# A change to a kernel

A Trainium2 kernel in raw Bass. Each change is traced through the code before it is run; then its result is given, and at the end why.

## The inputs

From the reference program:

~~~python
D_MODEL = 1024
BATCH = 1
SEQ = 512
DEPTH = 1
N_META = 16
CHUNK = 64
N_PAD = CHUNK - N_META
GLA_HEADS = 4
GLA_DK = 128
GLA_DV = 256
GLA_KEY = GLA_HEADS * GLA_DK
GLA_VAL = GLA_HEADS * GLA_DV
GATE_RANK = 16
GATE_TAU = 16.0
SSM_WIDTH = D_MODEL
SSM_GROUP = 16
SSM_GROUPS = SSM_WIDTH // SSM_GROUP
SSM_STATE = 64
D_FF = 4 * D_MODEL
EPS = 1e-6
Q_END = GLA_KEY
K_END = Q_END + GLA_KEY
V_END = K_END + GLA_VAL
R_END = V_END + GLA_VAL
A_END = R_END + GATE_RANK
U_END = A_END + SSM_WIDTH
G1_END = U_END + D_MODEL
IN_WIDTH = G1_END + D_MODEL
N_HEADS = 8
QK_NOPE_DIM = 64
QK_ROPE_DIM = 32
V_HEAD_DIM = 64
Q_LORA_RANK = 384
KV_LORA_RANK = 256
ROPE_BASE = 10000.0
Q_BLOCK = 128
QK_DIM = QK_NOPE_DIM + QK_ROPE_DIM
ATTN_WIDTH = N_HEADS * V_HEAD_DIM
CONV_CHANNELS = 512
CONV_KERNEL = 31
N_GROUPS = 4
EXPERTS_PER_GROUP = 8
TOP_K_IN_GROUP = 2
D_EXPERT = 128
IN_COLS = Q_LORA_RANK + KV_LORA_RANK + QK_ROPE_DIM + 2 * CONV_CHANNELS + 2 * D_MODEL
def setup_inputs(seed=0):
    out = dict(first_inputs(seed))
    for name, value in second_inputs(seed + 1).items():
        if name != "x":
            out[name + "_2"] = value
    return out
def setup_inputs(seed=0):
    import zlib
    import numpy as np
    out = dict(_drawn_inputs(seed))
    spreads = {}
    factors = {'a_re': 8.0,
     'b_re': 3.301,
     'b_im': 3.365,
     'c_re': 3.314,
     'c_im': 3.359,
     'b_glu': 4.515,
     'ada_b_2': 5.447,
     'norm1_g_2': 8.0,
     'norm2_g_2': 8.0,
     'q_norm_g_2': 8.0,
     'w_uq_2': 4.716,
     'kv_norm_g_2': 8.0,
     'conv_b_2': 8.0,
     'conv_ln_g_2': 8.0,
     'conv_ln_b_2': 8.0,
     'router_group_b_2': 8.0,
     'router_expert_b_2': 8.0,
     'final_norm_g_2': 2.754}
    for name, (base, spread) in spreads.items():
        noise = np.random.default_rng([zlib.crc32(name.encode()), seed]).standard_normal(out[name].shape)
        drawn = base * np.exp(spread * noise) if base else spread * noise
        out[name] = __import__('jax').numpy.asarray(drawn.astype(out[name].dtype))
    for name, factor in factors.items():
        out[name] = (out[name] * factor).astype(out[name].dtype)
    return out
~~~

## The kernel

This version passes the check below. Parts that the changes do not touch are left out, as marked.

~~~python
from contextlib import ExitStack
import math
import numpy as np
import concourse.bass as bass
from concourse import mybir
F32 = mybir.dt.float32
I32 = mybir.dt.int32
U32 = mybir.dt.uint32
F32R = mybir.dt.float32r
BF16 = mybir.dt.bfloat16
ALU = mybir.AluOpType
ACT = mybir.ActivationFunctionType
# ... lines 13 to 20 left out
PREP = 1152 + 576
# ... lines 22 to 54 left out
NB = 7
# ... lines 56 to 63 left out
ROW = 1024 + 8
# ... lines 65 to 79 left out
    def sig(self, *names):
        self.n += 1
        for name in names:
            self.table[name] = (self.sem, self.n)
        return self.sem, 1
    def own(self):
        return self.sem, self.n
    def end(self, *name):
        self.table[name] = (self.sem, self.n)
    def wait_ge(self, sem, value):
        if value > self.met.get(sem.name, 0):
            self.g.wait_ge(sem, value)
            self.met[sem.name] = value
class Banks:
    def __init__(self, banks):
        self.banks, self.place = banks, {}
# ... lines 96 to 100 left out
        before = self.tenant.get(i)
# ... lines 102 to 105 left out
    def close(self, *tile):
        self.open.discard(tile)
        i = self.place[tile]
        self.order.remove(i)
        self.order.append(i)
    def at(self, *tile):
        return self.banks[self.place[tile]][:, :]
def program(nc, W, wmoe, mcst, vecs, cst, xT, wal, wgu, bc, rw, posr, posc, xslot, yslot, prep, bbar, ushuf, yshuf, out):
    ctx = ExitStack()
    with ctx:
        MUL, ADD, SUB, MAX = ALU.mult, ALU.add, ALU.subtract, ALU.max
        def semaphore(name):
            return ctx.enter_context(nc.semaphore(name))
        pe_done, act_done, dve_done, pool_done = [semaphore(n) for n in ("pe_done", "act_done", "dve_done", "pool_done")]
        ring_landed = [semaphore(f"ring_landed{i}") for i in range(RING)]
        slot_landed = [semaphore(f"slot_landed{i}") for i in range(RING + 3)]
        block_landed = [semaphore(f"block_landed{i}") for i in range(2)]
        back_landed = [semaphore(f"back_landed{i}") for i in range(4)]
        x_landed = [semaphore(f"x_landed{i}") for i in range(4)]
# ... lines 125 to 130 stand in the diff
        us_landed = [semaphore(f"us_landed{i}") for i in range(2)]
        yb_landed = [semaphore(f"yb_landed{i}") for i in range(2)]
        bbar_stored, bbar_landed, own_landed = [semaphore(n) for n in ("bbar_stored", "bbar_landed", "own_landed")]
        iota_landed = semaphore("iota_landed")
        (vecs_landed, cst_landed, wal_landed, wgu_landed, bc_landed, pos_landed, route_landed, slots_cleared,
         rows_scattered, y_stored, out_stored) = [semaphore(n) for n in (
             "vecs_landed", "cst_landed", "wal_landed", "wgu_landed", "bc_landed", "pos_landed", "route_landed",
             "slots_cleared", "rows_scattered", "y_stored", "out_stored")]
# ... lines 139 to 141 left out
        def at(*name):
            if not counted:
                return values.get(name, (pe_done, 0))
            return values[name]
# ... lines 146 to 149 left out
        banks = Banks([ctx.enter_context(nc.psum_tensor(f"bank{i}", [128, 512], F32)) for i in range(8)])
# ... lines 151 to 157 left out
        def tile(name, at_, *dims, dt=F32):
            n = math.prod(dims)
            a = nc.alloc_sbuf_tensor_at(name, [128, n], dt, offset=base + 4 * at_)[:, :]
            if len(dims) == 2:
                a = a.rearrange("p (a b) -> p a b", b=dims[1])
            if len(dims) == 3:
                a = a.rearrange("p (a b c) -> p a b c", b=dims[1], c=dims[2])
            return a
# ... lines 166 to 168 left out
        def con(name):
            o, n = COFF[name]
            return ct[:, o:o + n]
        ident, ones, eps = con("ident"), con("ones"), con("eps")
# ... lines 173 to 178 left out
        zt = tile("zeros", 36376, ROW)
# ... lines 180 to 187 left out
        BC, EB, EA = tile("bc", 27600, 4, 512), tile("phasors", 33808, 9, 2, 32), tile("phasors8", 34384, 9, 2, 32)
        tP = tile("products_early", 29712, 1152)
# ... lines 190 to 195 stand in the diff
        BZ, BZ2 = BZ2[:, 0:1024].rearrange("p (q k m) -> p q k m", q=4, k=2), BZ2.rearrange("p (q x) -> p q x", q=4)
# ... lines 197 to 202 left out
        PK = [tile(f"weights_out{z}", 33808 + PREP * z, PREP) for z in range(2)]
        SZ = tile("mixed", 15552, 8, 512)
        sgz = [tile(f"sig_zs{z}", o, 512) for z, o in enumerate((19648, 34384, 36896, 36384))]
# ... lines 206 to 208 left out
        X, nrm, Z = tile("x", 4096, 8, 512), tile("norm_tmp", 8192, 4, 512), tile("z", 10240, 8, 512)
        rs, rs2 = nrm[:, 3, :], tile("ffn_scale", 36872, 512)
# ... lines 211 to 228 left out
        PB = [[tile(f"probs{z}{m}", o, 512) for m, o in enumerate(oo)]
              for z, oo in enumerate(((14336, 14848, 15360, 15872), (16384, 21112, 22648, 23160)))]
# ... lines 231 to 235 left out
        LT, L, HT = tile("logits_t", 10688, 512), tile("logits", 11200, 4, 36), tile("h_tokens", 11344, 4, ROW)
# ... lines 237 to 242 stand in the diff
        w3 = [tile(f"parts{z}", 22344 + 4096 * z, 2, 2048, dt=F32R) for z in range(2)]
        YS, PD = tile("block_out", 6160, 2, 512), tile("hidden", 7184, 2, 512)
        TH, TL = tile("hidden_high", 8208, 2, 256, dt=F32R), tile("hidden_low", 8720, 2, 256, dt=F32R)
        NS, NP, NG = RING + 3, 4, NB * 12
# ... lines 247 to 258 left out
        SET_OF = {c: (n, k) for n, cc in enumerate(SETS) for k, c in enumerate(cc)}
        def chunks(a):
            return a.rearrange("p (c t) -> p c t", t=64)
        def prepared(a, at_=0):
            d = a[:, 0:1152].rearrange("p (k x) -> p k x", k=2)
            e = a[:, 1152:PREP].rearrange("p (k q c) -> p k q c", k=2, q=4)
            return [d[:, k, :].rearrange("p (q j h) -> p q j h", q=4, j=9) for k in range(2)], e
        def by_token(k):
# ... lines 267 to 269 left out
        def b16(a):
            return a.unsqueeze(2).to_broadcast([128, 32, 16])
        def bc_(a, n):
            return a.unsqueeze(2).to_broadcast([128, 4, n])
        RO = {}
        _at = 0
# ... lines 276 to 282 stand in the diff
                _a = _a.rearrange("p (a b) -> p a b", b=_dims[1])
            if len(_dims) == 3:
                _a = _a.rearrange("p (a b c) -> p a b c", b=_dims[1], c=_dims[2])
            RO[_name] = _a
        LG, LE = L[:, :, 0:4], L[:, :, 4:36].rearrange("p m (g e) -> p m e g", g=4)
        ogf = RO["og"].rearrange("p m g -> p (m g)")
        def indexed(c):
            return bass.IndirectOffsetOnAxis(ap=IX[:, c:c + 1].bitcast(U32), axis=0)
        def tensor(g):
            p = Tally(g, pe_done, values)
            banks.begin()
            def fresh(*tile_):
                b, before = banks.take(*tile_)
                if before:
                    p.wait_ge(*at("free", *before))
                return b
            def mm(o, l, r, first, last_):
                return g.matmul(o, l, r, start=first, stop=last_, skip_group_check=True)
# ... lines 301 to 740 left out
            mm(b[:, 0:16], MCT[:, 0:128], ogf, True, True)
            mm(b[:, 16:32], ones, ogf, True, True).then_inc(*p.sig(("ranks",)))
# ... lines 743 to 750 left out
            def pick_block():
                p.wait_ge(*at("slot_hot"))
                p.wait_ge(*at("ht_out", 3))
                for hf in range(2):
                    b = fresh("xt", 0, hf)
                    for k in range(4):
                        for m in range(4):
                            c = slice(512 * hf + 128 * k, 512 * hf + 128 * k + 128)
# ... lines 759 to 764 stand in the diff
                    t = mm(b[:, 0:8], OH[:, m, :], HT[:, m, 1024:ROW], m == 0, m == 3)
                t.then_inc(*p.sig(("shares",)))
                banks.close("shares")
            def turn_block(n):
                for hf in range(2):
                    b = fresh("xt", n, hf)
                    p.wait_ge(block_landed[n % 2], 16 * ((n + 1) // 2))
                    for k in range(4):
                        t = g.transpose(b[:, 128 * k:128 * k + 128], XS[:, n % 2, 512 * hf + 128 * k:512 * hf + 128 * k + 128], ident)
# ... lines 774 to 794 left out
            def down(n, pr):
# ... lines 796 to 802 left out
                for hf in range(2):
                    b = banks.at("y", n, hf)
                    cols = slice(512 * hf, 512 * hf + 512)
# ... lines 806 to 812 left out
            for n in range(NB):
                for pr in range(4):
# ... lines 815 to 820 left out
                    if pr == 2 and n < NB - 1:
# ... lines 822 to 827 stand in the diff
                a.wait_ge(*landed(n))
                if ORDER[n] > 1:
                    a.wait_ge(*at("used", SPL[ORDER[n] - 2]))
                g.activation(wst[:, side(n), 0, :], ringt[:, n % RING, :], ACT.Copy).then_inc(*a.sig(("high", n)))
            def next_high(name, i):
                k = ORDER[UNIT[name, i]] + 1
                if k < len(SPL):
                    high(SPL[k])
            def copies(name, i, per, cuts, out_of, scale=None):
                for j in range(per * i, per * i + per):
                    for c in range(cuts):
                        a.wait_ge(*at(name, j, c))
                        b, o = banks.at(name, j, c), out_of(j, c)
                        if scale is None:
                            g.activation(o, b[:, 0:o.shape[1]], ACT.Copy).then_inc(*a.sig(("free", name, j, c), (name + "_out", j, c)))
                        else:
                            g.activation(o, b[:, 0:o.shape[1]], ACT.Copy, scale=scale).then_inc(*a.sig(("free", name, j, c), (name + "_out", j, c)))
# ... lines 845 to 852 left out
            def root_table():
                g.activation(small[:, 40:41], eps, ACT.Sqrt).then_inc(*a.sig())
            high(0)
            a.wait_ge(vecs_landed, 16)
            for k in range(8):
                a.wait_ge(x_landed[k // 2], 16)
                g.activation(xgh[:, k, :], HT0[:, k, :], ACT.Copy, scale=vec("g_mix_pre")[:, k:k + 1]).then_inc(*a.sig(("xg_high", k)))
# ... lines 860 to 863 left out
            root_table()
# ... lines 865 to 868 left out
            next_high("k", 1)
            a.wait_ge(*at("ms", "meta"))
            g.activation(rst[:, 0:16], banks.at("ms")[:, 16:32], ACT.Copy).then_inc(*a.sig(("free", "ms")))
            a.wait_ge(*at("ms", "scale"))
            g.activation(rst[:, 16:NT], banks.at("ms", "scale"), ACT.Copy).then_inc(*a.sig(("free", "ms", "scale"), ("rst",)))
            for k in range(8):
                a.wait_ge(*at("xn_value", k))
                g.activation(xnh[:, k, :], HT0[:, k, :], ACT.Copy).then_inc(*a.sig(("xn_high", k)))
            a.wait_ge(wal_landed, 16)
# ... lines 878 to 883 stand in the diff
            g.activation(rho8, mag, ACT.Exp, scale=8.0).then_inc(*a.sig(("rho8",)))
            g.activation(mag, mag, ACT.Exp).then_inc(*a.sig())
            g.activation(si, q1, ACT.Sin).then_inc(*a.sig())
# ... lines 887 to 893 stand in the diff
                    o = VV[:, m, 512 * half:512 * half + 512] if m < 4 else VM[0:16, 512 * half:512 * half + 512]
                    b = banks.at("v", half, m)
                    a.wait_ge(*at("v", half, m))
                    g.activation(o, b if m < 4 else b[0:16, :], ACT.Copy).then_inc(*a.sig(("free", "v", half, m), ("v_out", half, m)))
            v_out(0)
            for h in range(4):
                for z, (lo, hi) in enumerate(HALVES):
                    a.wait_ge(*at("gate", h, z))
                    g.activation(e1[:, h, lo:hi], banks.at("gate", h, z)[:, 0:hi - lo], ACT.Abs, bias=bg[:, h:h + 1]).then_inc(*a.sig(("gate_abs", h, z)))
            next_high("v", 2)
# ... lines 904 to 909 left out
            next_high("v", 3)
            v_out(1)
            def decays(h):
# ... lines 913 to 919 left out
                a.wait_ge(*at("out_decay", h))
# ... lines 921 to 926 stand in the diff
                for j in (2 * i, 2 * i + 1):
                    for c in range(2):
                        a.wait_ge(*at("u", j, c))
                        o = U[:, j, :, 33 * c:33 * c + 33].rearrange("p s c -> p c s")
                        g.activation(o, in_chunks(banks.at("u", j, c)[:, 0:264]), ACT.Copy).then_inc(*a.sig(("free", "u", j, c), ("u_out", j, c)))
                    a.wait_ge(*a.own())
                    g.dma_start(ushuf[j].rearrange("s p c -> p s c"), U[:, j, :, :]).then_inc(u_stored, 16)
            def gate_r(i):
                for j in (2 * i, 2 * i + 1):
# ... lines 936 to 943 left out
                    g.activation(rt[2 * z + 1], b, ACT.Copy).then_inc(*a.sig(("free", "r", j, 0), ("r_out", j)))
# ... lines 945 to 957 left out
            for h in range(4):
# ... lines 959 to 962 left out
                g.activation(kst, banks.at("kst", h).rearrange("p (a m) -> p a m", a=4), ACT.Copy).then_inc(*a.sig(("free", "kst", h)))
                a.wait_ge(*at("ksm", h))
                g.activation(ksm[0:16, :], banks.at("ksm", h)[0:16, 0:128], ACT.Copy).then_inc(*a.sig(("free", "ksm", h), ("k_meta", h)))
# ... lines 966 to 980 left out
            def spread(cb):
# ... lines 982 to 986 left out
                for k in range(2):
                    for e in range(2):
                        r = slice(64 * e, 64 * e + 64)
                        x = BB[r, k, 64 * cb:64 * cb + 64].rearrange("p (q h) -> p q h", q=4)
                        g.activation(BZ2[r, :, 128 * k + e:128 * k + e + 121:8], x, ACT.Copy, scale=1.0 - 2 * k).then_inc(*a.sig(("b_spread", cb)))
# ... lines 992 to 1293 left out
            def tokens(name, o, m):
                for hf in range(2):
                    a.wait_ge(*at(name, m, hf))
                    g.activation(o[:, m, 512 * hf:512 * hf + 512], banks.at(name, m, hf), ACT.Copy).then_inc(
# ... lines 1298 to 1306 left out
            g.activation(RO["eg"], RO["eg"], ACT.Exp).then_inc(*a.sig())
            g.activation(RO["exx"], RO["exx"], ACT.Exp).then_inc(*a.sig(("exps",)))
# ... lines 1309 to 1311 left out
            def part(c):
# ... lines 1313 to 1322 left out
                g.activation(parts[y][:, 0, :], slots[c % NS], ACT.Copy).then_inc(*a.sig(("part_high", c)))
            def turn_block(n):
                z = n % 2
                for hf in range(2):
# ... lines 1327 to 1329 left out
                    g.activation(XH[z][:, 4 * hf:4 * hf + 4, :], banks.at("xt", n, hf).rearrange("p (k m) -> p k m", k=4), ACT.Copy).then_inc(
                        *a.sig(("xt_high", n, hf)))
            def turn_hidden(n, pr):
# ... lines 1333 to 1335 left out
                g.activation(TH[:, pr % 2, :], banks.at("th", n, pr)[:, 0:256], ACT.Copy).then_inc(*a.sig(("th_high", n, pr)))
# ... lines 1337 to 1348 left out
            part(0)
# ... lines 1350 to 1355 stand in the diff
                    before = (n, pr - 1) if pr else (n - 1, 3)
# ... lines 1357 to 1361 left out
                        parts_for(PLACE[before[0], "dn", before[1]])
# ... lines 1363 to 1368 stand in the diff
                g.activation(XTK[:, m, :], HT[:, m, 0:1024], ACT.Square, accum_out=c).then_inc(*a.sig())
                a.wait_ge(*a.own())
                g.activation(c, c, ACT.Sqrt, scale=1.0 / 1024, bias=eps).then_inc(*a.sig(("y_root", m)))
        def low(t, g, n):
# ... lines 1373 to 1378 stand in the diff
                k = ORDER[UNIT[name, i]] + 1
                if k < len(SPL) and SPL[k] not in POOL_LOW:
                    low(v, g, SPL[k])
# ... lines 1382 to 1392 left out
            def k_out(j):
                for c, (lo, hi) in enumerate(HALVES):
# ... lines 1395 to 1398 left out
            for k in range(8):
                v.wait_ge(*at("xg_high", k))
                g.scalar_tensor_tensor(out=xgl[:, k, :], in0=HT0[:, k, :], scalar=vec("g_mix_pre")[:, k:k + 1], in1=xgh[:, k, :].bitcast(F32),
                                       op0=MUL, op1=SUB).then_inc(*v.sig(("xg", k)))
# ... lines 1403 to 1413 left out
            for k in range(9):
# ... lines 1415 to 1417 left out
                if k % 2:
                    v.wait_ge(*at("xn_high", k - 1))
                    g.tensor_tensor(xnl[:, k - 1, :], HT0[:, k - 1, :], xnh[:, k - 1, :].bitcast(F32), SUB).then_inc(*v.sig(("xn", k - 1)))
# ... lines 1421 to 1424 left out
            g.tensor_tensor(wall, walt, walh.bitcast(F32), SUB).then_inc(*v.sig(("wal",)))
            def alow_out():
                for h, (lo, hi) in enumerate(HALVES):
                    v.wait_ge(*at("alow", h))
                    g.tensor_copy(alow[0:16, lo:hi], banks.at("alow", h)[0:16, 0:hi - lo]).then_inc(*v.sig(("free", "alow", h), ("a_low",)))
# ... lines 1430 to 1440 left out
            def product(o, x, y):
# ... lines 1442 to 1449 left out
                g.tensor_tensor(o[:, :, 0, :], t[0], t[1], SUB).then_inc(*v.sig())
# ... lines 1451 to 1462 left out
            def phasors(x):
# ... lines 1464 to 1484 stand in the diff
                pw = [PW[:, :, k, gs].rearrange("p j g -> p g j").unsqueeze(3).to_broadcast([128, 4, 9, 16]) for k in range(2)]
                c_r, c_i = [x[:, gs, :].unsqueeze(2).to_broadcast([128, 4, 9, 16]) for x in (cr, ci)]
                t = [tD[:, k, :].rearrange("p (g j h) -> p g j h", g=4, j=9) for k in range(2)]
                if cb == 0:
                    v.wait_ge(bc_landed, 16)
                if cb > 1:
                    v.wait_ge(weights_stored[z], 16 * (cb // 2))
                for k, (x, y, op) in enumerate(((0, 1, SUB), (1, 0, ADD))):
                    v.wait_ge(*v.own())
                    g.tensor_tensor(t[0], pw[x], c_r, MUL).then_inc(*v.sig())
                    g.tensor_tensor(t[1], pw[y], c_i, MUL).then_inc(*v.sig())
                    v.wait_ge(*v.own())
                    g.tensor_tensor(WO[z][:, k, :], tD[:, 0, :], tD[:, 1, :], op).then_inc(*v.sig(("weights_out", cb)))
# ... lines 1498 to 1500 left out
            g.tensor_tensor(th, ai, dt_, MUL).then_inc(*v.sig())
# ... lines 1502 to 1507 stand in the diff
            g.memset(PW[:, 0, 1, :], 0.0).then_inc(*v.sig())
            for x in (EB, EA):
# ... lines 1510 to 1514 left out
            g.tensor_copy(EA[:, 1, 0, :], co).then_inc(*v.sig())
# ... lines 1516 to 1552 stand in the diff
                v.wait_ge(*at("log_gate", h))
                if h > 1:
# ... lines 1555 to 1559 left out
                g.tensor_tensor_scan(cs, con("reset"), cs, 0.0, MUL, ADD).then_inc(*v.sig())
                v.wait_ge(*v.own())
                cx = chunks(cs[:, 16:NT])
                g.tensor_tensor(chunks(ex0), cx, cx[:, :, 32:33].to_broadcast([128, 8, 64]), SUB).then_inc(*v.sig(("in_decay", h)))
                g.tensor_tensor(chunks(ex1[:, 16:NT]), cx[:, :, 63:64].to_broadcast([128, 8, 64]), cx, SUB).then_inc(*v.sig())
                g.tensor_tensor(ex1[:, 0:16], cs[:, 15:16].to_broadcast([128, 16]), cs[:, 0:16], SUB).then_inc(*v.sig(("out_decay", h)))
# ... lines 1566 to 1581 left out
                    g.scalar_tensor_tensor(out=O[:, j, :], in0=O[:, j, :], scalar=vec("gla_norm_g")[:, j:j + 1], in1=QK[:, 2 * z + 1, :],
                                           op0=MUL, op1=MUL).then_inc(*v.sig(("head", h, dv)))
# ... lines 1584 to 1589 stand in the diff
            g.tensor_scalar(zr, lr, -1.0, None, ADD).then_inc(*v.sig())
# ... lines 1591 to 1607 left out
            g.tensor_tensor(q1, q1, q2, SUB).then_inc(*v.sig())
# ... lines 1609 to 1616 left out
            g.tensor_tensor(ta, ta, tb, SUB).then_inc(*v.sig())
# ... lines 1618 to 1626 left out
            next_low("u", 0)
            weights_out(5)
            for h in range(4):
# ... lines 1630 to 1634 left out
                for m in range(4):
                    c = slice(128 * m, 128 * m + 128)
                    g.copy_predicated(SC[:, z, c], con("tril").bitcast(I32), banks.at("scores", h)[:, c]).then_inc(
                        *v.sig(("free", "scores", h), ("masked", h)))
                if h < 3:
                    next_low("u", h + 1)
                else:
                    next_low("r", 0)
                if h == 0:
                    for x in range(2):
                        v.wait_ge(turn_stored[x], 64)
                for c in range(8):
                    n, k = SET_OF[c]
                    b = banks.at("add", h, n)[:, 256 * k:256 * k + 256]
                    v.wait_ge(*at("add", h, n))
# ... lines 1650 to 1658 left out
                if h == 0:
                    weights_out(6)
# ... lines 1661 to 1691 left out
            def scan(cb):
# ... lines 1693 to 1700 left out
                g.tensor_tensor(t[2], s[0], e[:, 1], MUL).then_inc(*v.sig(("free", "sx", cb, 0)))
                v.wait_ge(*at("sx", cb, 1))
                g.tensor_tensor(t[1], s[1], e[:, 1], MUL).then_inc(*v.sig())
                g.tensor_tensor(t[3], s[1], e[:, 0], MUL).then_inc(*v.sig(("free", "sx", cb, 1)))
                v.wait_ge(*v.own())
                g.tensor_tensor(Zs[:, 0, :], tr[:, 0, :], tr[:, 1, :], ADD).then_inc(*v.sig())
                g.tensor_tensor(Zs[:, 1, :], tr[:, 2, :], tr[:, 3, :], SUB).then_inc(*v.sig())
# ... lines 1708 to 1731 left out
            def y_out(cb):
# ... lines 1733 to 1813 left out
            def residual(name, after, gain, then=None):
# ... lines 1815 to 2078 left out
            def first_max(oh_, x, m, n, rev, *name):
                v.wait_ge(*v.own())
                g.tensor_tensor(oh_, x, bc_(m, n), ALU.is_equal).then_inc(*v.sig())
                v.wait_ge(*v.own())
                g.tensor_tensor(oh_, oh_, rev.unsqueeze(1).to_broadcast([128, 4, n]), MUL).then_inc(*v.sig())
                v.wait_ge(*v.own())
                g.tensor_reduce(RO["km"], oh_, AX, MAX).then_inc(*v.sig())
                v.wait_ge(*v.own())
                g.tensor_tensor(oh_, oh_, bc_(RO["km"], n), ALU.is_equal).then_inc(*v.sig(*name))
            og_, eg, es, es2, exx = RO["og"], RO["eg"], RO["es"], RO["es2"], RO["exx"]
            o1, o2, wn, rk, nb, s4, bgr, ixf = [RO[n] for n in ("o1", "o2", "wn", "rk", "nb", "s4", "bgr", "ixf")]
            v.wait_ge(*v.own())
            g.tensor_reduce(RO["gm"], LG, AX, MAX).then_inc(*v.sig())
            v.wait_ge(*v.own())
            g.tensor_tensor(eg, LG, bc_(RO["gm"], 4), SUB).then_inc(*v.sig())
# ... lines 2094 to 2113 left out
            g.tensor_scalar(bgr, blk, s4[:, 1:2], None, ALU.is_ge).then_inc(*v.sig())
            for q in (2, 3):
                v.wait_ge(*v.own())
                g.scalar_tensor_tensor(out=bgr, in0=blk, scalar=s4[:, q:q + 1], in1=bgr, op0=ALU.is_ge, op1=ADD).then_inc(*v.sig())
            v.wait_ge(*v.own())
            g.tensor_tensor(ixf, bgr.unsqueeze(2).to_broadcast([128, NB, 12]), mult.unsqueeze(1).to_broadcast([128, NB, 12]), MUL).then_inc(*v.sig())
            v.wait_ge(*v.own())
            g.tensor_tensor(ixf, ixf, off.unsqueeze(1).to_broadcast([128, NB, 12]), ADD).then_inc(*v.sig())
            v.wait_ge(*v.own())
            g.tensor_copy(IX[:, 4:4 + NB * 12], ixf.rearrange("p b u -> p (b u)")).then_inc(*v.sig(("weight_rows",)))
            g.tensor_scalar(RO["s128"], s4, 128.0, None, MUL).then_inc(*v.sig())
            v.wait_ge(*v.own())
            g.tensor_tensor(rk[:, 0:4, :], rk[:, 0:4, :], RO["s128"].unsqueeze(1).to_broadcast([128, 4, 4]), ADD).then_inc(*v.sig())
# ... lines 2127 to 2129 left out
            g.tensor_reduce(RO["sl"], rk[:, 0:4, :], AX, ADD).then_inc(*v.sig())
            v.wait_ge(*v.own())
            g.tensor_copy(IX[:, 0:4], RO["sl"]).then_inc(*v.sig(("token_rows",)))
# ... lines 2133 to 2138 stand in the diff
            v.wait_ge(*v.own())
            g.tensor_reduce(RO["m1"], es, AX, MAX).then_inc(*v.sig())
            v.wait_ge(*v.own())
            g.tensor_tensor(exx, es, bc_(RO["m1"], 8), SUB).then_inc(*v.sig(("exp_in",)))
            first_max(o1, es, RO["m1"], 8, con("rev8"))
# ... lines 2144 to 2146 left out
            g.tensor_reduce(RO["m2"], es2, AX, MAX).then_inc(*v.sig())
            first_max(o2, es2, RO["m2"], 8, con("rev8"))
# ... lines 2149 to 2153 left out
            g.tensor_reduce(RO["sg"], eg, AX, ADD).then_inc(*v.sig())
            v.wait_ge(*v.own())
            g.reciprocal(RO["gv"], RO["sg"]).then_inc(*v.sig())
            g.tensor_reduce(RO["sw"], wn, AX, ADD).then_inc(*v.sig())
            v.wait_ge(*v.own())
            g.reciprocal(RO["sw"], RO["sw"]).then_inc(*v.sig())
            v.wait_ge(*v.own())
            g.tensor_tensor(RO["sw"], RO["sw"], RO["gv"], MUL).then_inc(*v.sig())
            v.wait_ge(*v.own())
# ... lines 2163 to 2168 stand in the diff
                v.wait_ge(*at("part_high", c))
                g.tensor_tensor(parts[y][:, 1, :], slots[c % NS], parts[y][:, 0, :].bitcast(F32), SUB).then_inc(*v.sig(("part", c)))
            def turn_block(n):
                z = n % 2
                for hf in range(2):
                    v.wait_ge(*at("xt_high", n, hf))
                    k = slice(4 * hf, 4 * hf + 4)
                    b = banks.at("xt", n, hf).rearrange("p (k m) -> p k m", k=4)
                    g.tensor_tensor(XL[z][:, k, :], b, XH[z][:, k, :].bitcast(F32), SUB).then_inc(*v.sig(("free", "xt", n, hf), ("xt_split", n, hf)))
            def turn_hidden(n, pr):
                z = pr % 2
                v.wait_ge(*at("th_high", n, pr))
                g.tensor_tensor(TL[:, z, :], banks.at("th", n, pr)[:, 0:256], TH[:, z, :].bitcast(F32), SUB).then_inc(
                    *v.sig(("free", "th", n, pr), ("th_split", n, pr)))
            def hidden(n, pr):
# ... lines 2184 to 2186 left out
                c = XS[:, z, 1024 + 2 * pr:1026 + 2 * pr].unsqueeze(2).to_broadcast([128, 2, 128])
# ... lines 2188 to 2190 left out
                g.tensor_tensor(d[:, 0], d[:, 0], gu[:, :, 1, :], MUL).then_inc(*v.sig(("free", "gu", n, pr)))
                v.wait_ge(*v.own())
                g.tensor_tensor(d[:, 0], d[:, 0], c, MUL).then_inc(*v.sig(("hidden", n, pr)))
            def block_out(n):
                for hf in range(2):
                    v.wait_ge(*at("y", n, hf))
                    v.wait_ge(*at("rows_out", 0))
# ... lines 2198 to 2204 stand in the diff
                    part(upto[0])
# ... lines 2206 to 2213 left out
            for n in range(NB):
                for pr in range(4):
# ... lines 2216 to 2225 left out
                    if pr == 2 and n < NB - 1:
                        turn_block(n + 1)
            turn_hidden(NB - 1, 3)
            block_out(NB - 1)
            v.wait_ge(*at("rows_out", 1))
            def finish(m):
                y = HT[:, m, 0:1024]
                v.wait_ge(*at("y_root", m))
                g.reciprocal(ss[:, 4 + m:5 + m], ss[:, m:m + 1]).then_inc(*v.sig())
# ... lines 2235 to 2243 stand in the diff
        def gpsimd(g):
            q = Tally(g, pool_done, values)
            def next_low(name, i):
                k = ORDER[UNIT[name, i]] + 1
                if k < len(SPL) and SPL[k] in POOL_LOW:
                    q.wait_ge(*q.own())
                    low(q, g, SPL[k])
# ... lines 2251 to 2259 left out
            for k in (1, 3, 5, 7):
                q.wait_ge(*at("xn_high", k))
                q.wait_ge(*q.own())
# ... lines 2263 to 2283 stand in the diff
            q.wait_ge(*at("parameters"))
# ... lines 2285 to 2296 left out
            next_low("r", 3)
            gate_r(3)
            for i in range(4):
                next_low("zg", i)
            next_low("zs", 0)
            def residual(name):
# ... lines 2303 to 2308 left out
            for k in (1, 3, 5, 7):
                q.wait_ge(*at("h2_shifted", k))
                q.wait_ge(*q.own())
                g.tensor_tensor(hl2[:, k, :], mt[:, k, :], hh2[:, k, :].bitcast(F32), SUB).then_inc(*q.sig(("h2_split", k)))
# ... lines 2313 to 2322 left out
            g.tensor_copy(KH[64:96, :, :], kpe[64:96, :].unsqueeze(1).to_broadcast([32, 8, 512])).then_inc(*q.sig(("kpe_ready",)))
            next_low("uq", 1)
            for c in range(4):
                q.wait_ge(*at("conv_sig", c))
                q.wait_ge(*q.own())
                g.tensor_tensor(CO[:, c, :], CO[:, c, :], nrm[:, c % 2, :], MUL).then_inc(*q.sig(("conv_silu", c)))
# ... lines 2329 to 2340 left out
                gather(c)
# ... lines 2342 to 2348 stand in the diff
            q.wait_ge(*at("end", "routing", "act"))
# ... lines 2350 to 2359 stand in the diff
                if n >= RING:
# ... lines 2361 to 2374 left out
            load(RING)
# ... lines 2376 to 2381 stand in the diff
            s.wait_ge(*at("end", "gla", "act"))
# ... lines 2383 to 2385 left out
            def load_prepared(cb):
# ... lines 2387 to 2389 left out
                g.dma_start(PK[cb % 2], prep[cb]).then_inc(prep_landed[cb % 2], 16)
# ... lines 2391 to 2429 left out
            g.dma_start(iota, mcst[:, MC:MC + 128]).then_inc(iota_landed, 16)
# ... lines 2431 to 2438 left out
            load_block(1)
# ... lines 2440 to 2445 stand in the diff
                s.wait_ge(*at("out", "rows", m))
                g.dma_start(out[128 * m:128 * m + 128, :], HT[:, m, 0:1024]).then_inc(out_stored, 16)
# ... lines 2448 to 2482 left out
    own = p[:, None] % 8 == np.arange(8)[None, :]
# ... lines 2484 to 2539 left out
def kernel(**inputs):
# ... lines 2541 to 2544 left out
    args = {k: nc.dram_tensor(f"in_{k}", v.shape, mybir.dt.from_np(v.dtype), kind="ExternalInput").ap()
            for k, v in arrays.items()}
    args["xslot"] = nc.dram_tensor("xslot", (128 * NB, ROW), F32, kind="Internal").ap()
    args["yslot"] = nc.dram_tensor("yslot", (128 * NB, 1024), F32, kind="Internal").ap()
    args["prep"] = nc.dram_tensor("prep", (8, 128, PREP), F32, kind="Internal").ap()
    args["ushuf"] = nc.dram_tensor("ushuf", (8, 8, 128, 66), F32, kind="Internal").ap()
    args["yshuf"] = nc.dram_tensor("yshuf", (8, 8, 128, 64), F32, kind="Internal").ap()
    args["bbar"] = nc.dram_tensor("bbar", (128, 1024), F32, kind="Internal").ap()
    args["out"] = nc.dram_tensor("out_y", (512, 1024), F32, kind="ExternalOutput").ap()
# ... lines 2554 to 2556 left out
~~~

## The check

Each version is built for the chip and then run in the instruction-level simulator with its race detector on. The run must end, and the outputs must be finite and agree with the reference within bounds. A version can fail by a data race, a semaphore race, a deadlock, NaN or inf, wrong values, a read of memory that it has not written, or a refusal by the build. The simulator fills memory that was never written with NaN and refuses most reads of bytes that still belong to an earlier tile. The race detector takes semaphore waits and drains, with what follows from them, as order. Queue order serves between TensorE's matmuls and transposes, except in the row-tile case below; on another engine it does not order a compute instruction's write after an earlier compute instruction's read, whatever the distance. It also counts as data races, when nothing orders them, two engines on one PSUM bank and 32-partition quadrant, reads included; two matmuls from different row tiles of one tiling mode into one bank and quadrant; and two Pool instructions in which different Q7 cores both read or both write the same 16 partitions, the cores being counted from each operand's start partition. A wait on an engine's compute instruction covers its earlier compute instructions. Most reads of SBUF or PSUM bytes last written under another tensor's name are refused, padding included.

## Change 1, to the kernel above

~~~diff
--- before.py
+++ after.py
@@ -125,6 +125,7 @@
         res_landed = [semaphore(f"res_landed{i}") for i in range(2)]
         weights_stored = [semaphore(f"weights_out_stored{i}") for i in range(2)]
         turn_stored = [semaphore(f"turns_stored{i}") for i in range(2)]
+        late_stored = semaphore("late_turns_stored")
         ya_stored = [semaphore(f"ya_stored{i}") for i in range(2)]
         u_stored = semaphore("u_stored")
         prep_landed = [semaphore(f"prep_landed{i}") for i in range(2)]
@@ -190,6 +191,7 @@
         tE, tD, tB = [tP[:, 0:n].rearrange("p (k x) -> p k x", k=k) for n, k in ((1152, 4), (1152, 2), (1024, 2))]
         WO = [tile(f"weights_out_early{z}", 30864 + 1152 * z, 2, 576) for z in range(2)]
         TU = [tile(f"turns_early{z}", 34960 + 576 * z, 2, 288) for z in range(2)]
+        tU, TV = tile("products_pool", 25488, 4, 288), tile("turns_pool", 26640, 2, 288)
         own = tile("own_group", 4744, 8)
         BB, KT, RHO = tile("bbar_in", 0, 2, 512), tile("toeplitz", 1024, 8, 128), tile("moduli", 4224, 2, 4, 65)
         BZ2 = tile("b_spread", 13920, 4 * 258)
@@ -237,6 +239,7 @@
         RT, IX = tile("routing", 15472, 640), tile("indices", 16112, NB * 12 + 4).bitcast(I32)
         XTK, ROWS, dg = tile("x_tokens", 16200, 4, 1024), tile("rows", 20296, 2, 1024), tile("diag", 27768, 16, 128)
         iota, OH = tile("iota", 36688, 128), tile("slot_one_hot", 36816, 4, 128)
+        OHL, OHT = nrm[:, 3, :].rearrange("p (m s) -> p m s", m=4), con("reset")[:, 0:512]
         XS = tile("block", 0, 2, ROW)
         XH = [tile(f"block_high{z}", 2064 + 1024 * z, 8, 128, dt=F32R) for z in range(2)]
         XL = [tile(f"block_low{z}", 4112 + 1024 * z, 8, 128, dt=F32R) for z in range(2)]
@@ -276,7 +279,7 @@
         for _name, _dims in (("gm", (4,)), ("km", (4,)), ("sg", (4,)), ("gv", (4,)), ("m1", (4,)), ("m2", (4,)), ("sw", (4,)),
                              ("og", (4, 4)), ("eg", (4, 4)), ("es", (4, 8)), ("es2", (4, 8)), ("exx", (4, 8)), ("o1", (4, 8)),
                              ("o2", (4, 8)), ("wn", (4, 8)), ("tmp4", (4, 8, 4)), ("rk", (8, 4)), ("nb", (4,)), ("s4", (4,)),
-                             ("s128", (4,)), ("bgr", (NB,)), ("sl", (4,)), ("ixf", (NB, 12))):
+                             ("s128", (4,)), ("bgr", (NB,)), ("sl", (4,)), ("sll", (4,)), ("ixf", (NB, 12))):
             _a = RT[:, _at:_at + math.prod(_dims)]
             _at += math.prod(_dims)
             if len(_dims) == 2:
@@ -759,6 +762,12 @@
                             t = mm(b[:, 128 * k:128 * k + 128], HT[:, m, c], OH[:, m, :], k == 0 and m == 0, k == 3 and m == 3)
                     t.then_inc(*p.sig(("xt", 0, hf)))
                     banks.close("xt", 0, hf)
+                b = fresh("last_hot")
+                p.wait_ge(*at("last_hot"))
+                for m in range(4):
+                    t = g.transpose(b[:, 128 * m:128 * m + 128], OHL[:, m, :], ident)
+                t.then_inc(*p.sig(("last_turned",)))
+                banks.close("last_hot")
                 b = fresh("shares")
                 p.wait_ge(*at("token_weights"))
                 for m in range(4):
@@ -822,6 +831,13 @@
                         turn_block(n + 1)
             turn_hidden(NB - 1, 3)
             down(NB - 1, 3)
+            p.wait_ge(*at("hot_turned"))
+            for m in range(4):
+                for hf in range(2):
+                    b = fresh("by_token", m, hf)
+                    p.wait_ge(*at("last_y", hf))
+                    mm(b, OHT[:, 128 * m:128 * m + 128], YS[:, hf, :], True, True).then_inc(*p.sig(("by_token", m, hf)))
+                    banks.close("by_token", m, hf)
         def scalar(g):
             a = Tally(g, act_done, values)
             def high(n):
@@ -878,6 +894,7 @@
             g.activation(walh, walt, ACT.Copy).then_inc(*a.sig(("wal_high",)))
             a.wait_ge(vecs_landed, 16)
             g.activation(dt_, ls, ACT.Exp).then_inc(*a.sig(("dt",)))
+            next_high("v", 0)
             a.wait_ge(*at("xn", 6))
             a.wait_ge(*at("xn", 7))
             a.wait_ge(*at("ssm_angle"))
@@ -887,7 +904,6 @@
             g.activation(co, q1, ACT.Abs).then_inc(*a.sig(("ssm_abs",)))
             a.wait_ge(*at("ssm_cos"))
             g.activation(co, co, ACT.Sin).then_inc(*a.sig(("ssm_sin",)))
-            next_high("v", 0)
             next_high("v", 1)
             def v_out(half):
                 for m in range(5):
@@ -921,6 +937,8 @@
                 g.activation(ex1, ex1, ACT.Exp, scale=sc).then_inc(*a.sig())
                 g.activation(dc[:, z, 1:9], chunks(cs[:, 16:NT])[:, :, 63], ACT.Exp, scale=sc).then_inc(*a.sig(("decayed", h)))
             def u_out(i):
+                if i == 0:
+                    a.wait_ge(late_stored, 64)
                 if i == 2:
                     a.wait_ge(bbar_stored, 16)
                     a.wait_ge(*at("weights_out", 7))
@@ -1350,6 +1368,8 @@
             part(1)
             upto[0] = 2
             turn_block(0)
+            a.wait_ge(*at("last_turned"))
+            g.activation(OHT, banks.at("last_hot"), ACT.Copy).then_inc(*a.sig(("free", "last_hot"), ("hot_turned",)))
             for n in range(NB):
                 for pr in range(4):
                     parts_for(PLACE[n, "ex", 2 * pr])
@@ -1363,6 +1383,7 @@
                     if pr == 2 and n < NB - 1:
                         turn_block(n + 1)
             turn_hidden(NB - 1, 3)
+            root_table()
             for m in range(4):
                 c = ss[:, m:m + 1]
                 a.wait_ge(*at("y_added", m))
@@ -1373,6 +1394,18 @@
             t.wait_ge(*at("high", n))
             hi = wst[:, side(n), 0, :].bitcast(F32)
             g.tensor_tensor(wst[:, side(n), 1, :], ringt[:, n % RING, :], hi, SUB).then_inc(*t.sig(("low", n), ("released", n)))
+        def turns(t, g, scratch, o, cb):
+            gs = slice(4 * cb, 4 * cb + 4)
+            xa = [EA[:, :, k, gs].rearrange("p a q -> p q a").unsqueeze(3).to_broadcast([128, 4, 9, 8]) for k in range(2)]
+            xb = [EB[:, 0:8, k, gs].rearrange("p b q -> p q b").unsqueeze(2).to_broadcast([128, 4, 9, 8]) for k in range(2)]
+            x = [scratch[:, k, :].rearrange("p (q a b) -> p q a b", q=4, a=9) for k in range(4)]
+            o = [o[:, k, :].rearrange("p (q a b) -> p q a b", q=4, a=9) for k in range(2)]
+            t.wait_ge(*t.own())
+            for n, (i, j) in enumerate(((0, 0), (1, 1), (0, 1), (1, 0))):
+                g.tensor_tensor(x[n], xa[i], xb[j], MUL).then_inc(*t.sig())
+            t.wait_ge(*t.own())
+            g.tensor_tensor(o[0], x[0], x[1], SUB).then_inc(*t.sig())
+            g.tensor_tensor(o[1], x[2], x[3], ADD).then_inc(*t.sig(("turns", cb)))
         def vector(g):
             v = Tally(g, dve_done, values)
             def next_low(name, i):
@@ -1464,21 +1497,6 @@
                 product(x[:, 2:3], x[:, 1:2], x[:, 1:2])
                 product(x[:, 3:5], x[:, 1:3], x[:, 2:3].to_broadcast([128, 2, 2, 32]))
                 product(x[:, 5:9], x[:, 1:5], x[:, 4:5].to_broadcast([128, 4, 2, 32]))
-            def turns(cb):
-                z = cb % 2
-                if cb > 1:
-                    v.wait_ge(turn_stored[z], 16 * (cb // 2))
-                gs = slice(4 * cb, 4 * cb + 4)
-                xa = [EA[:, :, k, gs].rearrange("p a q -> p q a").unsqueeze(3).to_broadcast([128, 4, 9, 8]) for k in range(2)]
-                xb = [EB[:, 0:8, k, gs].rearrange("p b q -> p q b").unsqueeze(2).to_broadcast([128, 4, 9, 8]) for k in range(2)]
-                t = [tE[:, k, :].rearrange("p (q a b) -> p q a b", q=4, a=9) for k in range(4)]
-                v.wait_ge(*v.own())
-                for n, (i, j) in enumerate(((0, 0), (1, 1), (0, 1), (1, 0))):
-                    g.tensor_tensor(t[n], xa[i], xb[j], MUL).then_inc(*v.sig())
-                v.wait_ge(*v.own())
-                o = [TU[z][:, k, :].rearrange("p (q a b) -> p q a b", q=4, a=9) for k in range(2)]
-                g.tensor_tensor(o[0], t[0], t[1], SUB).then_inc(*v.sig())
-                g.tensor_tensor(o[1], t[2], t[3], ADD).then_inc(*v.sig(("turns", cb)))
             def weights_out(cb):
                 z = cb % 2
                 gs = slice(4 * cb, 4 * cb + 4)
@@ -1502,6 +1520,7 @@
             v.wait_ge(*v.own())
             reduce_angle(q1, th, nn)
             g.tensor_scalar(q1, q1, PI_IN, -PI_IN, ALU.min, MAX).then_inc(*v.sig(("ssm_angle",)))
+            next_low("v", 0)
             v.wait_ge(*at("ssm_abs"))
             g.tensor_scalar(co, co, -1.0, math.pi / 2, MUL, ADD).then_inc(*v.sig(("ssm_cos",)))
             g.memset(PW[:, 0, 0, :], 1.0).then_inc(*v.sig())
@@ -1516,37 +1535,37 @@
             g.tensor_copy(EA[:, 1, 1, :], si).then_inc(*v.sig())
             v.wait_ge(*v.own())
             phasors(PW)
+            alow_out()
             unit(EA[:, 1])
             product(EA[:, 2:3], EA[:, 1:2], EA[:, 1:2])
             product(EA[:, 3:4], EA[:, 2:3], EA[:, 2:3])
             product(EB[:, 1:2], EA[:, 3:4], EA[:, 3:4])
             unit(EB[:, 1])
+            next_low("v", 1)
             phasors(EB)
             v.wait_ge(*v.own())
             g.tensor_copy(EA[:, 1], EB[:, 8]).then_inc(*v.sig())
             unit(EA[:, 1])
             phasors(EA)
-            next_low("v", 0)
-            for cb in range(4):
-                turns(cb)
-            next_low("v", 1)
-            alow_out()
-            weights_out(0)
-            weights_out(1)
+            v.end("phasors")
             for h in range(4):
                 for z, (lo, hi) in enumerate(HALVES):
                     v.wait_ge(*at("gate_abs", h, z))
                     g.tensor_scalar(LA[:, h, lo:hi], banks.at("gate", h, z)[:, 0:hi - lo], bg[:, h:h + 1], 0.0, ADD, ALU.min).then_inc(
                         *v.sig(("free", "gate", h, z)))
             next_low("v", 2)
-            v.wait_ge(*v.own())
-            weights_out(2)
+            for cb in range(2):
+                turns(v, g, tE, TU[cb], cb)
+            v.wait_ge(*v.own())
             for h in range(4):
                 v.wait_ge(*at("gate_ln", h))
                 g.tensor_tensor(LA[:, h, :], LA[:, h, :], e1[:, h, :], SUB).then_inc(*v.sig(("log_gate", h)))
             next_low("v", 3)
-            for cb in range(4, 8):
-                turns(cb)
+            for cb in range(2, 4):
+                v.wait_ge(turn_stored[cb % 2], 16)
+                turns(v, g, tE, TU[cb % 2], cb)
+            weights_out(0)
+            weights_out(1)
             def decays(h):
                 z = h % 2
                 cs = LA[:, h, :]
@@ -1584,6 +1603,7 @@
             decays(0)
             v.end("la_read")
             next_low("q", 0)
+            weights_out(2)
             weights_out(3)
             next_low("q", 1)
             weights_out(4)
@@ -2133,6 +2153,7 @@
             v.wait_ge(iota_landed, 16)
             for m in range(4):
                 g.tensor_scalar(OH[:, m, :], iota, RO["sl"][:, m:m + 1], None, ALU.is_equal).then_inc(*v.sig(("slot_hot",)))
+            g.tensor_scalar(RO["sll"], RO["sl"], -128.0 * (NB - 1), None, ADD).then_inc(*v.sig())
             g.tensor_tensor(RO["tmp4"], LE, og_.unsqueeze(2).to_broadcast([128, 4, 8, 4]), MUL).then_inc(*v.sig())
             v.wait_ge(*v.own())
             g.tensor_reduce(es, RO["tmp4"], AX, ADD).then_inc(*v.sig())
@@ -2163,6 +2184,8 @@
             g.tensor_tensor(wn, wn, bc_(RO["sw"], 8), MUL).then_inc(*v.sig())
             v.wait_ge(*v.own())
             g.tensor_copy(HT[:, :, 1024:ROW], wn).then_inc(*v.sig(("token_weights",)))
+            for m in range(4):
+                g.tensor_scalar(OHL[:, m, :], iota, RO["sll"][:, m:m + 1], None, ALU.is_equal).then_inc(*v.sig(("last_hot",)))
             v.end("end", "routing", "dve")
             def part(c):
                 y = c % NP
@@ -2198,7 +2221,7 @@
                     if n:
                         v.wait_ge(y_stored, 16 * n)
                     g.tensor_tensor(YS[:, hf, :], banks.at("y", n, hf), ROWS[:, 0, 512 * hf:512 * hf + 512], MUL).then_inc(
-                        *v.sig(("free", "y", n, hf), ("y_out", n)))
+                        *v.sig(("free", "y", n, hf), ("y_out", n), ("last_y", hf)))
             upto = [0]
             def parts_for(c):
                 while upto[0] < min(c + NP, NG):
@@ -2235,9 +2258,11 @@
                 v.wait_ge(*v.own())
                 g.scalar_tensor_tensor(out=y, in0=y, scalar=ss[:, 4 + m:5 + m], in1=ROWS[:, 1, :], op0=MUL, op1=MUL).then_inc(*v.sig(("out", "rows", m)))
             for m in range(4):
-                v.wait_ge(back_landed[m], 16)
-                v.wait_ge(*at("xtk_out", 3))
-                g.tensor_tensor(HT[:, m, 0:1024], HT[:, m, 0:1024], XTK[:, m, :], ADD).then_inc(*v.sig(("y_added", m)))
+                v.wait_ge(*at("residual", m))
+                for hf in range(2):
+                    y = HT[:, m, 512 * hf:512 * hf + 512]
+                    v.wait_ge(*at("by_token", m, hf))
+                    g.tensor_tensor(y, y, banks.at("by_token", m, hf), ADD).then_inc(*v.sig(("free", "by_token", m, hf), ("y_added", m)))
                 if m:
                     finish(m - 1)
             finish(3)
@@ -2263,21 +2288,28 @@
                 g.tensor_tensor(xnl[:, k, :], HT0[:, k, :], xnh[:, k, :].bitcast(F32), SUB).then_inc(*q.sig(("xn", k)))
             q.wait_ge(*q.own())
             g.memset(zt, 0.0).then_inc(*q.sig(("zeros",)))
-            q.wait_ge(slots_cleared, 16 * NB)
+            q.wait_ge(slots_cleared, 16 * (NB + 1))
             def store_turns(cb):
                 q.wait_ge(*at("turns", cb))
                 g.dma_start(prep[cb][:, 1152:PREP], TU[cb % 2].rearrange("p k x -> p (k x)")).then_inc(turn_stored[cb % 2], 16)
+            def late_turns(cb):
+                if cb > 4:
+                    q.wait_ge(late_stored, 16 * (cb - 4))
+                turns(q, g, tU, TV, cb)
+                q.wait_ge(*q.own())
+                g.dma_start(prep[cb][:, 1152:PREP], TV.rearrange("p k x -> p (k x)")).then_inc(late_stored, 16)
             def store_weights(cb):
                 q.wait_ge(*at("weights_out", cb))
                 g.dma_start(prep[cb][:, 0:1152], WO[cb % 2].rearrange("p k x -> p (k x)")).then_inc(weights_stored[cb % 2], 16)
+            q.wait_ge(*at("phasors"))
             for cb in range(4):
+                late_turns(cb + 4)
                 store_turns(cb)
             for cb in range(3):
                 store_weights(cb)
-            for cb in range(4, 8):
-                store_turns(cb)
             for z in range(2):
-                q.wait_ge(turn_stored[z], 64)
+                q.wait_ge(turn_stored[z], 32)
+            q.wait_ge(late_stored, 64)
             g.memset(SC, 0.0).then_inc(*q.sig(("scores_zero",)))
             store_weights(3)
             store_weights(4)
@@ -2342,7 +2374,7 @@
             q.wait_ge(*at("ht_out", 3))
             q.wait_ge(*at("token_rows"))
             q.wait_ge(*at("token_weights"))
-            q.wait_ge(slots_cleared, 16 * NB)
+            q.wait_ge(slots_cleared, 16 * (NB + 1))
             for m in range(4):
                 g.indirect_dma_start(xslot, indexed(m), HT[:, m, :], None).then_inc(rows_scattered, 16)
             q.wait_ge(*at("end", "routing", "pe"))
@@ -2350,10 +2382,14 @@
             q.wait_ge(*at("end", "routing", "dve"))
             for c in range(NS, NG):
                 gather(c)
-            q.wait_ge(y_stored, 16 * NB)
+            q.wait_ge(y_stored, 16 * (NB - 1))
             q.wait_ge(rows_scattered, 64)
             for m in range(4):
                 g.indirect_dma_start(HT[:, m, 0:1024], None, yslot, indexed(m)).then_inc(back_landed[m], 16)
+            q.wait_ge(*at("xtk_out", 3))
+            for m in range(4):
+                q.wait_ge(back_landed[m], 16)
+                g.tensor_tensor(HT[:, m, 0:1024], HT[:, m, 0:1024], XTK[:, m, :], ADD).then_inc(*q.sig(("residual", m)))
         def sync(g):
             s = Tally(g, None, values)
             def load(n):
@@ -2376,6 +2412,7 @@
             s.wait_ge(*at("zeros"))
             for b in range(NB):
                 g.dma_start(xslot[128 * b:128 * b + 128, :], zt).then_inc(slots_cleared, 16)
+            g.dma_start(yslot[128 * (NB - 1):128 * NB, :], zt[:, 0:1024]).then_inc(slots_cleared, 16)
             here = UNIT["r", 1] + RING + 1
             loads(RING + 1, here)
             s.wait_ge(*at("end", "gla", "pe"))
@@ -2440,6 +2477,8 @@
             for n in range(NB):
                 if 0 < n < NB - 1:
                     load_block(n + 1)
+                if n == NB - 1:
+                    break
                 s.wait_ge(*at("y_out", n))
                 g.dma_start(yslot[128 * n:128 * n + 128, :], YS.rearrange("p a m -> p (a m)")).then_inc(y_stored, 16)
             for m in range(4):
~~~

### Trace

1. The hunks in order:
   - New semaphore `late_stored`.
   - New tiles `tU` (words 25488 to 26639) and `TV` (26640 to 27215).
   - `OHL` is a view of `nrm[:, 3, :]` (9728 to 10239); `OHT` is a view of `con("reset")`.
   - `sll` joins the routing scratch.
   - PE: four transposes into bank `last_hot`, and eight `by_token` matmuls at the end.
   - ACT: `next_high("v", 0)` moves up, `u_out(0)` waits `late_stored`, `OHT` is copied, `root_table()` is added.
   - `turns` moves to a shared function.
   - DVE: `next_low("v", ...)`, `alow_out`, `turns` and `weights_out` are reordered; `sll`, `OHL` and `last_y` are added; the final add reads PSUM.
   - Pool: `slots_cleared` waits rise to 16*(NB+1), `late_turns` computes cb 4 to 7, `turn_stored` is awaited at 32, `y_stored` at 16*(NB-1), and the XTK add arrives.
   - Sync: the last 128 rows of yslot are zeroed, and the last YS store is dropped.

2. Does the routing scratch still fit 640 words? The dims are 28 for the first seven, 32 for og and eg, 192 for the six (4, 8) tiles, 128 tmp4, 32 rk, 4 nb, 4 s4, 4 s128, 7 bgr, 4 sl, 4 sll, 84 ixf. The sum is 523, so it fits.

3. Is `OHL` intact when the PE reads it? Printed late tiles nearby are TL (8720 to 9231) and logits_t from 10688, so 9728 to 10239 is clear of both. DVE writes it through the norm_tmp name, and the PE waits `at("last_hot")`, whose recorded value is the m = 3 write. `sll` was written long before and own waits stand between. `iota` is read before `end routing dve`. This place holds on the printed lines.

4. Is `OHT` safe? ACT copies it from bank `last_hot` after `last_turned`, and the PE waits `hot_turned` before the matmuls. The printed earlier reader of "reset" is `tensor_tensor_scan` in `decays`, many phases back. Shapes: OHT[:, 128m:128m+128] holds slot by token, YS[:, hf, :] holds slot by 512 columns, so the output is token by 512 columns, exactly one bank.

5. Does `last_y` name the last block? `block_out` overwrites the entry for every n, leaving n = 6. There DVE waits `y_stored` 16*6 = 96. Sync stores n = 0 to 5 and breaks at n = 6, giving 96. Pool waits 16*(7-1) = 96. The counts agree.

6. Are the last 128 yslot rows defined for the indirect read? Sync stores `zt[:, 0:1024]`, ROW being 1032. `slots_cleared` then totals 7*16 + 16 = 128, and both printed Pool waits ask for 16*8 = 128. Tokens of block 6 fetch zero and receive YS through `by_token`; other tokens get zero from the one-hot.

7. Is the final add ordered? Pool waits `back_landed[m]` and `xtk_out`, adds in place and signals `("residual", m)`. DVE waits that and `by_token`, then takes one PSUM and one SBUF operand. ACT's Square overwrites XTK[:, m] only after `y_added`, so after Pool's read.

8. Is `TV` reused too early? cb = 4 has no wait; cb = 5 waits 16, 6 waits 32, 7 waits 48, each after a single further DMA was issued, so no two stores fill one count. Pool's own wait precedes the DMA. `tU` is guarded by the own wait at the head of `turns`. EA and EB are complete at `v.end("phasors")`, which Pool awaits. The Trainium skill's GPSIMD page gives Pool no barrier between its cores, but the semaphore waits stand between writer and reader here.

9. Is `TU` reused safely on DVE? cb 0 and 1 need none; cb 2 and 3 wait `turn_stored[cb % 2]` at 16. Pool issues late 4, store 0, late 5, store 1, late 6, store 2, late 7, store 3, so 16 arrives on each before DVE's third and fourth trips.

10. Which increments does `turn_stored` now receive? The only printed increment is in `store_turns`: `.then_inc(turn_stored[cb % 2], 16)`. It is called in `for cb in range(4)`; the loop `for cb in range(4, 8): store_turns(cb)` is removed. Hence turn_stored[0] gets cb 0 and 2, that is 32, and turn_stored[1] gets cb 1 and 3, also 32. The four late stores raise `late_stored` to 64 instead. Pool's own wait was lowered to 32 to match.

11. Do other waits on `turn_stored` ask for more? In DVE's head loop, a printed line that no hunk touches reads `if h == 0: for x in range(2): v.wait_ge(turn_stored[x], 64)`. In the older version four stores per semaphore gave exactly 64. Now the ceiling is 32. Could the two semaphores be supplied elsewhere? The name turn_stored appears in no other printed increment, and the two stores per parity are the whole of the early turns. The wait is therefore unsatisfiable: 64 > 32 for x = 0 already.

12. What follows from the stop? DVE halts at h = 0, before the loop `for c in range(8)` over `add`. Its later signals never come, so PE, ACT and sync stall behind it, and the output rows are never stored. The wait is unconditional at h = 0 on every schedule.

13. Could an earlier hang or fault precede it? `alow_out` now comes before `next_low("v", 1)`; the PE order of alow against v2 is left out, so nothing is settled there. `next_high("v", 0)` moved ahead of the ssm waits and depends on the PE's `used` of an earlier unit, also left out. Either would only be another hang. The early tenants of words 25488 to 27215 are partly unprinted; the added `late_stored` wait at `u_out(0)` covers the printed successor.

14. Weighing: the last-block path, the zeroed rows and the late turns hold on the printed lines. The certain fault is DVE's leftover wait for 64 on semaphores that end at 32. The forecast is that the run stops with DVE waiting for ever, a deadlock.

Verdict before the run: it deadlocks (chance of passing: 3 in 100).

### Result

The version deadlocked.

~~~text
DeadlockException: Deadlock detected!
simulate(): machine quiescent with 41 timeline(s) still parked — deadlock:
  core 0 I-10292: parked on SemWait { wait: SyncWait { sync_type: semaphore, id: 127, ant_name: Some("turns_stored0"), wait_mode: sem_ge_imm, wait_value: Some(64), wait_reg: None }, receive_overhead_ns: 11 }
  core 0 I-1034: parked on SemWait { wait: SyncWait { sync_type: semaphore, id: 102, ant_name: Some("dve_done"), wait_mode: sem_ge_imm, wait_value: Some(266), wait_reg: None }, receive_overhead_ns: 29 }
~~~

## Trying a fix

Step 11 found it: `turns_stored0` with `wait_value` 64 is the `turn_stored[x]` wait at `h == 0`, whose supply is now 32. The `dve_done` 266 wait is another timeline's; the message prints two of 41. The count must match the two early stores per semaphore.

~~~diff
--- before.py
+++ after.py
@@ -1663,5 +1663,5 @@
                 if h == 0:
                     for x in range(2):
-                        v.wait_ge(turn_stored[x], 64)
+                        v.wait_ge(turn_stored[x], 32)
                 for c in range(8):
                     n, k = SET_OF[c]
~~~

Each `turn_stored` ends at 32, so the wait is met and still proves that every store out of `TU` has landed. The late stores read `TV`, whose reuse `late_stored` guards in `u_out(0)` and on Pool. The risk is a fault behind the stop: a left-out wait on `turn_stored`, or a left-out writer over `tU`, `TV` or `OHL`. No printed line shows one, so passing is likely. Chance of passing: 85 in 100.

The patched version passed the check.

The run confirms that 32 meets DVE's wait at `h == 0` and that no second fault showed; on a chip the patched version was not run. The patch cures the fault: the wait still covers every store out of `TU`, and the change is kept whole, with nothing given up. The forecast's risk about left-out waits and writers did not come true in this run. That the wait in `u_out(0)` guards the reuse of `TV`, as the try says, rests on the place of `U`, which is not printed.

## Why change 1 failed

A wait for at least a count passes only if the increments left on that semaphore can reach it. Before the change, `store_turns` ran for cb 0 to 7, four stores of 16 for each parity, which met the line exactly. A chip would hang too: the Trainium skill's page on debugging hangs names unsatisfiable semaphore waits as a cause.

The trace in hindsight. The forecast was right, and by the real cause. Steps 10 and 11 decided it, and they hold. Step 13 rested on left-out lines, about `alow_out`, `next_high("v", 0)` and the early tenants of words 25488 to 27215, and the place of `U`, which it takes as their successor, is not printed. The patched version keeps those lines, so its pass settles them for the simulator, and for the chip nothing.

To carry over. When a change takes increments away from a semaphore, as by moving some stores to another, recount its final value and compare it with every remaining wait on it, on every engine, including waits in lines that the diff leaves alone.
